# A change to a kernel

A Trainium2 kernel in raw Bass. Each change is traced through the code before it is run; then its result is given, and at the end why.

## The inputs

From the reference program:

~~~python
D_MODEL = 1024
BATCH = 1
SEQ = 256
DEPTH = 2
GRID_W = 64
CTX_LEN = 256
N_MIXERS = 2
N_A_LAYERS = (DEPTH + 1) // 2
N_B_LAYERS = DEPTH // 2
D_FF = 2816
N_MOD = 9
EPS = 1e-6
ROPE_BASE = 10000.0
Q_BLOCK = 128
NEG_INF = -1e30
A_HEADS = 8
A_HEAD_DIM = 64
A_V_DIM = 2 * A_HEAD_DIM
A_QKV_COLS = 3 * A_HEADS * A_V_DIM
A_WIDTH = A_HEADS * A_V_DIM
B_Q_HEADS = 16
B_KV_HEADS = 4
B_HEAD_DIM = 64
B_GROUP = B_Q_HEADS // B_KV_HEADS
B_QKV_COLS = (B_Q_HEADS + 2 * B_KV_HEADS) * B_HEAD_DIM
B_WIDTH = B_Q_HEADS * B_HEAD_DIM
WINDOW = 128
BAND_BLOCK = 128
N_BRANCH = 4
A_HEADS_2 = 4
A_HEAD_DIM_2 = 128
A_WIDTH_2 = A_HEADS_2 * A_HEAD_DIM_2
IDX_HEADS = 4
IDX_DIM = 64
TOPK_MAX = 256
CB_WIDTH = 512
CB_CONV = 31
CC_WIDTH = 512
CC_CONV = 3
SB_HEADS = 4
SB_HEAD_DIM = 128
SB_WIDTH = SB_HEADS * SB_HEAD_DIM
FFN_CONV = 3
ROPE_THETA = 500000.0
ROT_FRACTION_DIV = 4
BLOCK_Q = 128
NORM_EPS = 1e-6
N_IN = sum(SPLIT_SIZES)
_drawn_inputs = setup_inputs
def setup_inputs(seed=0):
    out = dict(first_inputs(seed))
    for name, value in second_inputs(seed + 1).items():
        if name != "x":
            out[name + "_2"] = value
    return out
def setup_inputs(seed=0):
    import zlib
    import numpy as np
    out = dict(_drawn_inputs(seed))
    spreads = {}
    factors = {'b_q_gain': 6.836,
     'b_k_gain': 6.495,
     'b_sink': 8.0,
     'g_qa_2': 7.305,
     'g_ka_2': 6.951,
     'g_kidx_2': 3.006,
     'cb_conv_b_2': 2.858,
     'cb_ln_b_2': 5.791}
    for name, (base, spread) in spreads.items():
        noise = np.random.default_rng([zlib.crc32(name.encode()), seed]).standard_normal(out[name].shape)
        drawn = base * np.exp(spread * noise) if base else spread * noise
        out[name] = __import__('jax').numpy.asarray(drawn.astype(out[name].dtype))
    for name, factor in factors.items():
        out[name] = (out[name] * factor).astype(out[name].dtype)
    return out
~~~

## The kernel

This version passes the check below. Parts that the changes do not touch are left out, as marked.

~~~python
import math
from collections import Counter
import numpy as np
import concourse.bass as bass
from concourse import mybir
from concourse.alu_op_type import AluOpType as ALU
F32 = mybir.dt.float32
F32R = mybir.dt.float32r
I32 = mybir.dt.int32
ACT = mybir.ActivationFunctionType
AX = mybir.AxisListType.X
P = 128
D = 1024
KC = D // P
SEQ = 256
CTX = 256
BOTH = SEQ + CTX
DEPTH = 2
D_FF = 2816
PARTS = (slice(0, SEQ), slice(SEQ, BOTH))
FC = D_FF // P
HALF = FC // 2
# ... lines 23 to 42 left out
RING = 3
RAWS = 4
SLOT = KC * 2 * P
# ... lines 46 to 86 left out
    half = HD // 4
# ... lines 88 to 91 left out
    for to, of, n in axial_swaps():
# ... lines 93 to 136 left out
        half = rot // 2
# ... lines 138 to 146 left out
    def __init__(self, name, n, kc, cols, src, by, dmas=1, first=0):
        self.name, self.n, self.kc, self.cols, self.src, self.by = name, n, kc, cols, src, by
        self.dmas, self.first = dmas, first
class Unit:
    def __init__(self, run, j):
        self.run, self.j, self.at = run, j, run.first + j
        self.t0 = run.t0 + j
        self.slot = self.t0 % RING
        self.low = self.t0 % RAWS
        self.count = self.t0 + 1
        self.out = run.f0 + j + 1
def build(nc, x_t, vecs, consts, positions, cond_rows, ada_first, ada_t, pre_wi, pre_wo, post_wi, post_wo, a_w_qkv, a_w_o, b_w_qkv, b_w_o,
# ... lines 159 to 169 left out
    unit_done, hi_ready, lo_ready = (nc.alloc_semaphore(n) for n in ("unit_done", "hi_ready", "lo_ready"))
    stages, counts = [], {}
    units, psum_users, program, ada_units, chunks = [], [], [], [], []
    turns, turns_landed = {}, [0, 0]
    class Stage:
        def __init__(self, kind, run=None, N=SEQ, h=None, name=None, l=None, gate=None, gain=None, waits=(), x=None, ready=None,
                     after=None, mod=None, layer=None, which=None, wi=None, wo=None, dim=None, dest=None, ch0=0, rot=None, cos=None,
                     sin=None, tiles=None, items=(), scale=None, v=None, out=None, per=None,
                     pair=None, i=None, filler=None, steps=(), conv=None, next=None, early=0, runs=(), beside=(), late=(), pos=0, ahead=None):
            self.late, self.behind, self.angles, self.taps = late, None, None, None
            self.pos, self.select, self.centre, self.late_from = pos, None, None, None
            self.tail = stages[-1] if stages and stages[-1].kind == "heads" else None
            self.opens = stages[-1] if stages and stages[-1].kind == "norm" else None
            self.deferred, self.raw, self.again = None, False, None
            self.leads = None
            self.beside, self.ahead, self.follows, self.begun = beside, ahead, None, 0
            self.kind, self.run, self.N, self.h, self.name, self.l, self.x = kind, run, N, h, name, l, x
            self.gate, self.gain, self.waits, self.ready, self.after, self.mod = gate, gain, waits, ready, after, mod
            self.layer, self.which, self.wi, self.wo, self.pair = layer, which, wi, wo, pair
            self.dim, self.dest, self.ch0, self.rot, self.cos, self.sin = dim, dest, ch0, rot, cos, sin
# ... lines 190 to 195 stand in the diff
            for name, n in events.items():
                counts[name] = counts.get(name, 0) + n
            return self
    def add(run, filler=()):
        run.t0 = len(units)
        units.extend((run, j) for j in range(run.n))
        run.free = "psum_read_" + run.by
        run.f0 = counts.get(run.free, 0)
        psum_users.extend((run.free, run.f0 + j + 1) for j in range(run.n))
        counts[run.free] = run.f0 + run.n
        for j in range(run.n):
            program.extend(("chunk", a.first + k) for a, k in share_of(filler, j, run.n))
# ... lines 208 to 212 left out
    def ada(which):
        run = Run("ada", len(which) * PER_MOD, ADA_K, ADA_COLS, ada_src, None)
        run.t0 = 0
        ada_units.extend((run, j) for j in range(run.n))
        s = Stage("ada", layer=0, which=which, run=run)
# ... lines 218 to 231 left out
        return s.takes(ada_done=run.n, ada_rows=2 * len(which), ada_turned=len(which), mods_summed=len(which),
                       mods_ready=sum(w in (1, 2, 4, 7, 8) for w in which))
    def mods(layer, which):
        s = Stage("mods", layer=layer, which=which)
        s.first = len(chunks)
        s.steps = [(w, c) for w in which for c in range(KC)]
        chunks.extend((layer, w * KC + c) for w, c in s.steps)
        return s.takes(dot_done=2 * len(s.steps), mods_kept=len(which), mods_ready=sum(w in (1, 2, 4, 7, 8) for w in which))
# ... lines 240 to 244 left out
    def statistics(N, after):
        s = Stage("statistics", N=N, after=after)
        s.parts = PARTS if after is not None and N == BOTH else (slice(0, N),)
        per = 0 if after is None else after.run.cols // P
        sums = KC + 2 * per * (len(s.parts) - 1)
        return s.takes(squares_ready=sums, square_added=sums, square_summed=len(s.parts), log_ready=len(s.parts),
                       rstd_ready=len(s.parts), lat_done=len(s.parts) - 1 and 2, lat_kept=len(s.parts) - 1 and 2)
    def norm(N, after, mod=None, gain=None, before="ffn_in", raw=False):
# ... lines 253 to 256 left out
        s.takes(h_lo=n, h_hi_act=n)
# ... lines 258 to 270 left out
    def ffn(N, wi, wo, gate, fills=((), (), (), ())):
        for half in range(2):
            filler = [mods(layer, which) for layer, which in fills[2 * half]]
            wi_run = add(Run("wi", HALF, KC, 2 * P, two_of(wi, half * HALF * P, wi, D_FF + half * HALF * P), "dve", 2), filler)
            first = Stage("ffn_in", N=N, run=wi_run, h=norms[-1], filler=filler).takes(silu_ready=HALF, act_hi=HALF, act_lo=HALF)
# ... lines 276 to 279 left out
    def head_units(run, N, dim, dest, ch0, rot, cos, sin, gain, name=None):
# ... lines 281 to 290 left out
        u.takes(head_tables=1 if gain and rot else 0, head_kept=n, head_squares=n if dim else 0, head_sums=n if dim else 0,
                head_log=n if dim else 0, head_rstd=n if dim else 0, head_rotated=n if rot else 0, head_cos=n, head_summed=n, head_done=n)
# ... lines 293 to 295 left out
    def plan_layer0():
        first = statistics(BOTH, None)
        ada(range(0, 2)).first = first
        program.append(("begin", 0))
        norm(BOTH, None, mod=(0, 0))
        x = ffn(BOTH, pre_wi[0], pre_wo[0], (0, 2), fills=([(0, range(2, 4))], [(0, range(4, 5))], [(0, range(5, 8))], []))
        norm(BOTH, x, mod=(0, 1), before="heads")
# ... lines 303 to 309 left out
        s.takes(scores_ready=2 * NI, score_max=NI, neg_max=NI, probs_ready=2 * NI, prob_sums=NI,
                prob2_scaled=NI, attn_ready=NI, attn_turned=NI, turned_copied=NI, out_head=A_HEADS, out_kept=A_HEADS,
                lam_step=4, lam_exp=1, out_squares=A_HEADS, out_sums=A_HEADS, out_log=A_HEADS, out_rstd=A_HEADS, out_full=A_HEADS, out_hi=A_HEADS, out_ready=A_HEADS)
        run = add(Run("dwo", 4, KC, 2 * P, cols_of(a_w_o[0], 0, 2 * P), "dve"))
        x = Stage("proj", run=run, N=BOTH, gate=(0, 5), x="h", ready=("out_ready", s.b["out_ready"]))
        x.begun, s.before = KC - 1, x
        norm(BOTH, x, mod=(0, 2))
        return ffn(BOTH, post_wi[0], post_wo[0], (0, 8),
                   fills=([(0, range(8, 9)), (1, range(0, 1))], [(1, range(1, 2))], [(1, range(2, 5))], []))
    def plan_layer1(x):
        norm(BOTH, x, mod=(1, 0))
        x = ffn(BOTH, pre_wi[1], pre_wo[1], (1, 2), fills=([(1, range(5, 7))], [], [(1, range(7, 9))], []))
        norm(BOTH, x, mod=(1, 1), before="heads")
# ... lines 323 to 330 left out
        s.takes(s_tables=3, s_scores=n, s_max=n, s_neg=n, s_shift=n, s_probs=2 * n, s_sink=n, s_total=n,
                s_rcp=n, s_attn=2 * n, s_turned=2 * n, s_copied=2 * n, s_chunk=n // 2, s_hi=n // 2, s_out=n // 2)
        run = add(Run("gwo", 4, KC, 2 * P, cols_of(b_w_o[0], 0, 2 * P), "dve"))
        x = Stage("proj", run=run, N=SEQ, gate=(1, 5), x="h", ready=("s_out", s.b["s_out"]))
        norm(SEQ, x, mod=(1, 2))
        first = len(stages)
# ... lines 337 to 340 left out
    def plan_second(l, x):
# ... lines 342 to 348 left out
        g.takes(glu_sig=4, glu_kept=2, conv_pad=1, conv_first=2 * CB_TAPS, conv_steps=CB_TAPS, conv_steps_product=CB_TAPS - 1)
# ... lines 350 to 353 left out
        c.takes(cc_gate=4, cc_pad=1, cc_steps=CC_TAPS, cc_steps_product=CC_TAPS - 1, cc_full=4, cc_hi=4, cc_out=4)
# ... lines 355 to 367 left out
        sel.takes(iw_turned=1, iw_kept=1, idx_scores=nt, idx_relu=2 * nt, idx_sum=nt * HEADS2, top_steps=nt * 22, sel_mask=nt)
# ... lines 369 to 372 left out
        def gates_of(i, first=0, n=4):
            return add(Run("gate", n, KC, 2 * P, cols_of(w, OFF["gate"] + i * D + first * 2 * P, 2 * P), "act", first=first))
        def branch_of(i, wo, first=0, n=4):
# ... lines 376 to 386 left out
        a.takes(s_scores=HEADS2, s_masked=HEADS2, s_neg=HEADS2, s_probs=nt * HEADS2, s_rcp=HEADS2, s_attn=nt * HEADS2,
                s_turned=HEADS2, s_copied=HEADS2, s_chunk=HEADS2, s_hi=HEADS2, s_out=HEADS2)
# ... lines 389 to 396 left out
        oc = Stage("branch", run=whole_branch_of(w_oc), x="oc", pos=1, l=l, late=(oc_gates, od_gates),
                   waits=[("cc_out", c.b["cc_out"] + 4), (od_gates.run.free, od_gates.run.f0 + 2)]).takes(merged=4, late_gates=4, gated_half=2)
        ob_gates = Stage("gates", run=gates_of(1), i=1, pos=3, l=l, h=h, waits=[(oc.run.free, oc.run.f0 + 2)])
        od = Stage("branch", run=whole_branch_of(w_od), x="od", pos=2, l=l, waits=[("od_out", t.b["od_out"] + HEADS2)]).takes(merged=4, gated_half=2)
# ... lines 401 to 403 left out
        n.takes(ln_sum=1, ln_mean=1, ln_mid=4, ln_sq=4, ln_var=1, ln_log=1, ln_rstd=1, ln_out=4, ln_act=4, ln_hi=4, ob_out=4)
# ... lines 405 to 407 left out
        for st, per, at_most in ((g, 2, 4), (c, 2, 12), (q_heads, 1, 2), (v, 1, 2), (a, 1, 4), (ob_gates, 4, CB_TAPS)):
# ... lines 409 to 413 left out
        run = add(Run("merge", 4, KC, 2 * P, cols_of(w_merge[l], 0, 2 * P), "dve"))
        x = Stage("proj", run=run, N=SEQ, x="h", ready=("m_lo", m.b["m_lo"]))
        norm(SEQ, x, gain=f"g_ffn{l}", before="conv_in", raw=True)
        for half in range(2):
            wi_run = add(Run("wi", HALF, KC, 2 * P, two_of(w_gate[l], half * HALF * P, w_up[l], half * HALF * P), "dve", 2))
            f = Stage("conv_in", run=wi_run, l=l, i=half, h=norms[-1], x="raw")
            f.takes(cin_pad=1, gated=HALF, tap0=HALF, tap1=HALF, tap2=HALF, silu_ready=HALF, act_hi=HALF, act_lo=HALF)
            wo_run = add(Run("wd", KC, HALF, P, cols_of(w_down[l], 0, P, half * HALF, HALF), "dve"))
            x = Stage("proj", run=wo_run, N=SEQ, x="act", ready=("act_lo", f.b["act_lo"]))
# ... lines 423 to 428 left out
    def place(name, shape, where=None, dt=F32):
        n = 1
        for d in shape:
            n *= d
        if where is None:
            where = at[0]
            at[0] += (n * 4 + 63) // 64 * 64
        t = nc.alloc_sbuf_tensor_at(name, [P, n], dt, offset=where)
        return t[:, :] if len(shape) == 1 else t[:, :].rearrange("p (a n) -> p a n", a=shape[0])
    raw = [place(f"raw{i}", (SLOT,)) for i in range(RAWS)]
    w_lo = [place(f"w_lo{i}", (SLOT,), base + i * SLOT * 4, F32R) for i in range(RAWS)]
    w_hi = [place(f"w_hi{i}", (SLOT,), dt=F32R) for i in range(RING)]
    chunk_at = at[0]
    chunk_w = [place(f"chunk_w{i}", (D,)) for i in range(2)]
    cond_all = place("cond_all", (2, D))
# ... lines 444 to 449 stand in the diff
    stats = place("stats", (64,))
    pos_i = place("pos_i", (1, SEQ), chunk_at, I32)
    rot_gain = place("rot_gain", (2, P))
    ident_r = place("ident_r", (P,), chunk_at + SEQ * 4, F32R)
    band_r = place("band_r", (2 * SEQ,), chunk_at + SEQ * 4 + P * 4, F32R)
    arena = at[0]
    ARENA = 48 * 1024
# ... lines 457 to 462 stand in the diff
    branch = {n: tuple(over(f"{n}_{half}", 16 + 8 * i + 4 * k, (4, SEQ), F32R) for k, half in enumerate(("hi", "lo")))
              for i, n in enumerate(("oa", "ob", "oc", "od"))}
    turned_qk, turned_gk = place("turned_qk", (4, SEQ), chunk_at), over("turned_gk", 20, (4, SEQ))
    cb_in, cb_sum = place("cb_in", (4, SEQ + CB_TAPS - 1), chunk_at), over("cb_sum", 28, (4, SEQ))
    cc_b, cc_sum = over("cc_b", 32, (4, SEQ)), over("cc_sum", 36, (4, SEQ))
    cb_product, cc_product = over("cb_product", 36, (4, SEQ)), place("cc_product", (4, SEQ), chunk_at + 5 * 1024)
    cc_in = over("cc_in", 40, (4, SEQ + CC_TAPS - 1))
    iq, ik, iw_sb = over("iq", 44.25, (2, SEQ)), over("ik", 46.25, (1, SEQ)), over("iw_sb", 47.25, (2, HEADS2))
    iw_rows = over("iw_rows", 24, (SEQ,))
    spare = [place(f"spare{i}", (KC, BOTH), h_at + i * KC * BOTH * 4)[:, :, SEQ:BOTH] for i in range(2)]
    sqk, aq, ak = spare[0], spare[1][:, 0:4, :], spare[1][:, 4:8, :]
    merged = spare[1]
    raw_hi, raw_lo = h_hi[:, :, SEQ:BOTH], h_lo[:, :, SEQ:BOTH]
# ... lines 476 to 478 left out
    def tmp(name, at_kb, shape, dt=F32):
        return place(name, shape, temp + int(at_kb * 1024), dt)
# ... lines 481 to 503 left out
    ps = [nc.alloc_psum_tensor(f"ps{i}", [P, 2, 512], F32) for i in range(RING)]
# ... lines 505 to 523 left out
    S = {name: nc.alloc_semaphore(name) for name in counts}
    pos_landed = nc.alloc_semaphore("pos_landed")
    turn_landed = [nc.alloc_semaphore(f"turn_landed{i}") for i in range(2)]
    x_landed, vec_landed, early_landed, con_landed, out_stored, cond_cleared, cond_ready, cond_landed, cond_all_ready = (
        nc.alloc_semaphore(n) for n in ("x_landed", "vec_landed", "early_landed", "con_landed", "out_stored", "cond_cleared",
# ... lines 529 to 531 left out
    for kind, n in program:
# ... lines 533 to 543 left out
    for i, (kind, n) in enumerate(whole_loads):
        per_slot[i % RAWS] += 16 * (units[n] if kind == "unit" else ada_units[n])[0].dmas
# ... lines 546 to 549 left out
    def raw_of(kind, n):
        i = n if kind == "ada" else len(ada_units) + n
        return raw[i % RAWS], landed_sem[i % RAWS], landed[i]
    def next_split(u):
        return Unit(*split_unit(u.t0 + 2)) if u.t0 + 2 < len(units) else None
    def split_unit(t):
        run, j = units[t]
        return run, j
    BUF = dict(qk=qk, gq=gq, gk=gk, aq=aq, ak=ak, iq=iq, ik=ik)
    VALUES = dict(v=v_lat, gv=gv)
    XS_VALUES = dict(av=0, sv=4)
    def values_of(name, k, cols):
        if name in VALUES:
            return VALUES[name][:, k, cols]
        at_col = SEQ + cols.start % SEQ
# ... lines 565 to 570 stand in the diff
        two, nm = 2 * ((s.b["head_done"] + i) % 2), s.run.cols // P
        return (turned_qk if s.dest == "qk" else turned_gk)[:, two:two + nm, :]
    def oa_of(chunk):
        return tuple(t[:, chunk, 0:SEQ] for t in branch["oa"])
    def waits_of(eng, s):
        for name, count in s.waits:
            eng.wait_ge(S[name], count)
    block = nc.Block()
    with block:
        @block.sync
        def _(sp):
            def turn(t):
                s, j, _ = turns[t]
                g = s.b["head_done"] + j
                two, nm = 2 * (g % 2), s.run.cols // P
# ... lines 586 to 589 left out
                for to, of, n in axial_swaps():
                    sp.dma_start(o[to:to + n], kept[of:of + n, two:two + nm, 0:SEQ]).then_inc(turn_landed[g % 2], 16)
            sp.dma_start(vec_sb, vecs[:, :]).then_inc(vec_landed, 16)
            sp.dma_start(con_sb[:, 0:EARLY_CON], consts[:, 0:EARLY_CON]).then_inc(early_landed, 16)
            sp.dma_start(xs, x_t.rearrange("(c p) n -> p c n", p=P)).then_inc(x_landed, 16)
            for kind, n in loads:
                if kind == "chunk":
                    layer, at_f = chunks[n]
                    if n >= 2:
                        sp.wait_ge(S["dot_done"], 2 * n - 2)
                    sp.dma_start(chunk_w[n % 2], ada_t[layer][at_f * P:(at_f + 1) * P, :]).then_inc(chunk_landed[n % 2], 16)
                    continue
                if kind == "unit" and n >= RAWS:
                    sp.wait_ge(unit_done, n - RAWS + 1)
# ... lines 604 to 607 left out
                if (kind, n) == ("unit", positions_at):
                    sp.wait_ge(S["dot_done"], 2 * len(chunks))
# ... lines 610 to 615 left out
                for c0, src in run.src(j):
                    sp.dma_start(dst[:, :, c0:c0 + src.shape[2]], src).then_inc(landing, 16)
                if (kind, n) == ("unit", 2):
# ... lines 619 to 621 left out
            sp.dma_start(out.rearrange("(c p) n -> p c n", p=P), xs[:, :, 0:SEQ]).then_inc(out_stored, 16)
            sp.wait_ge(out_stored, 16)
        @block.tensor
        def _(pe):
            def open_unit(u, half=None):
                pe.wait_ge(lo_ready if half is None else half, u.count)
                if u.t0 >= RING:
                    free, count = psum_users[u.t0 - RING]
                    pe.wait_ge(S[free], count)
            def weights(buf, u, k, m0, width):
                at_k = k * u.run.cols + m0
                return buf[:, at_k:at_k + width]
            def products(u, x, tok, k, m, o=None):
                o = ps[u.slot][:, m, tok] if o is None else o
                hi = weights(w_hi[u.slot], u, k, m * P, P)
                x_hi, x_lo = x
# ... lines 638 to 643 stand in the diff
                    open_unit(u)
                first = ready is not None and u.j == 0
                blocks = range(run.cols // P)
                for k, m in [(k, m) for k in range(begun, run.kc) for m in blocks] if first else [(k, m) for m in blocks for k in range(run.kc)]:
                    if first and m == 0:
                        pe.wait_ge(S[ready[0]], ready[1] + k + 1)
                    last = products(u, x, slice(0, N), k, m)
                last.then_inc(unit_done, 1)
            def part(u, x, tok, ready=None, between=None):
                blocks = range(u.run.cols // P)
                for k in range(u.run.kc):
                    if ready is not None:
                        pe.wait_ge(S[ready[0]], ready[1] + k + 1)
                    for m in blocks:
                        last = products(u, x, tok, k, m)
# ... lines 659 to 661 left out
            def rounded_first(u, x, tok, between=None):
                blocks = range(u.run.cols // P)
                open_unit(u, hi_ready)
                for k in range(KC):
                    for m in blocks:
                        o, hi = ps[u.slot][:, m, tok], weights(w_hi[u.slot], u, k, m * P, P)
# ... lines 668 to 677 left out
            def square_sums(st, p):
                tok = st.parts[p]
                per = 0 if st.after is None else st.after.run.cols // P
                pe.wait_ge(S["square_added"], st.b["square_added"] + KC + 2 * per * p)
# ... lines 682 to 684 left out
            def first_opening(u, v, x, name, count):
                blocks, (lat, ctx) = range(u.run.cols // P), PARTS
                def by_hi(w, k):
                    for m in blocks:
                        o, hi = ps[w.slot][:, m, lat], weights(w_hi[w.slot], w, k, m * P, P)
# ... lines 690 to 709 left out
                for k in range(KC):
                    pe.wait_ge(S[name], count + KC + k + 1)
                    for w in (u, v):
                        for m in blocks:
                            last = products(w, x, ctx, k, m)
                        if k == KC - 1:
                            last.then_inc(unit_done, 1)
            def opening(s, x):
# ... lines 718 to 723 left out
                if s.N == BOTH:
# ... lines 725 to 728 left out
                    part(u, x, PARTS[1], (name, count + KC)).then_inc(unit_done, 1)
                    part(v, x, PARTS[1]).then_inc(unit_done, 1)
                    return
                if norm.deferred is not None:
                    open_unit(u)
                    part(u, x, PARTS[0], (name, count)).then_inc(unit_done, 1)
                    rounded_first(v, x, PARTS[0], (1, norm.st, 1)).then_inc(unit_done, 1)
                    return
                open_unit(u)
                if norm.raw:
                    part(u, x, PARTS[0], (name, count)).then_inc(unit_done, 1)
                    square_sums(norm.st, 0)
                    open_unit(v)
                    part(v, x, PARTS[0]).then_inc(unit_done, 1)
# ... lines 743 to 745 left out
                def with_low(k):
                    pe.wait_ge(S[name], count + k + 1)
                    for w in (u, v):
# ... lines 749 to 751 left out
                        if k == KC - 1:
                            last.then_inc(unit_done, 1)
# ... lines 754 to 763 left out
            def ending(s, x):
# ... lines 765 to 769 left out
                apart(u, x, 1, s.next.st).then_inc(unit_done, 1)
                apart(v, x, 1).then_inc(unit_done, 1)
# ... lines 772 to 778 left out
            def beside(s, n, m):
                st, u = s.beside[n]
                run = u.run
                x_hi, x_lo = x_of(st)
# ... lines 783 to 789 left out
                for k in range(run.kc):
                    hi = weights(w_hi[u.slot], u, k, m * P, P)
                    if chunked:
                        pe.wait_ge(S[st.ready[0]], st.ready[1] + k + 1)
# ... lines 794 to 796 left out
                if m == 1:
                    last.then_inc(unit_done, 1)
# ... lines 799 to 801 left out
            def ada_step(s, k):
                kind, j, bank_i, before = s.steps[k]
# ... lines 804 to 834 left out
            def dense_run(s):
                ready = s.h[:2] if s.again is not None else s.h if s.ready is None else s.ready
                x, start, end = x_of(s), 0, s.run.n
                waits_of(pe, s)
                if s.opens is not None:
                    opening(s, x)
                    start = 2
                if s.again is not None:
                    x, start = (h_hi, h_lo), 3
                    third = Unit(s.run, 2)
                    open_unit(third)
                    part(third, x, PARTS[0], ready).then_inc(unit_done, 1)
                if s.next is not None and len(s.next.parts) == 2:
                    end -= 2
                if s.x == "act" and s.N == SEQ:
# ... lines 850 to 856 stand in the diff
                    keep_awake(8)
                    square_sums(s.next.st, 0)
                    keep_awake(10)
            def shared_last(s, x, ready):
                two, last = (Unit(s.run, 0), Unit(s.run, 1)), s.run.kc - 1
                for u in two:
                    open_unit(u)
# ... lines 864 to 873 stand in the diff
                ready = s.h[0], s.h[1] + (KC if N < s.h[2].N or N == BOTH else 0)
                if s.opens is not None:
                    opening(s, (h_hi, h_lo))
                for j in range(run.n):
                    if s.opens is None or j >= 2:
                        dense(Unit(run, j), N, (h_hi, h_lo), ready)
                    if j:
                        head_products(s, j - 1)
                    elif s.tail:
                        head_products(s.tail, s.tail.run.n - 1)
            def head_products(s, i):
                run, N, b = s.run, s.N, s.b
                nm = run.cols // P
                two = 2 * ((b["head_done"] + i) % 2)
                if s.dim:
# ... lines 889 to 893 left out
                    ones = con("blocks" if s.dim == HD else "ones")
# ... lines 895 to 906 left out
            def values(s):
                run = s.run
                for j in range(run.n):
# ... lines 910 to 916 left out
                    for i in range(s.tiles):
# ... lines 918 to 922 left out
                        for k in range(KC):
                            hi, lo = weights(w_hi[u.slot], u, k, 0, run.cols), weights(w_lo[u.low], u, k, 0, run.cols)
# ... lines 925 to 934 left out
                    last.then_inc(unit_done, 1)
# ... lines 936 to 948 left out
            def diff(s):
# ... lines 950 to 986 left out
                u, ready = Unit(s.before.run, 0), s.before.ready
                open_unit(u)
                pe.wait_ge(S["probs_ready"], b["probs_ready"] + 2 * NI)
                for k in range(s.before.begun):
                    pe.wait_ge(S[ready[0]], ready[1] + k + 1)
# ... lines 992 to 1085 left out
            def iw(s):
# ... lines 1087 to 1089 left out
                for k in range(KC):
                    hi, lo = weights(w_hi[u.slot], u, k, 0, HEADS2), weights(w_lo[u.low], u, k, 0, HEADS2)
# ... lines 1092 to 1094 left out
                last.then_inc(unit_done, 1)
# ... lines 1096 to 1188 left out
            def branch_out(s):
                def weigh(u):
                    x, k4 = x_of(s), range(u.run.kc)
                    first = s.ready is not None and u.j == 0
                    open_unit(u)
                    order = [(k, m) for k in k4 for m in (0, 2)] + [(k, m) for m in (1, 3) for k in k4]
                    for k, m in order if first else [(k, m) for m in range(4) for k in k4]:
                        if first and m == 0:
                            pe.wait_ge(S[s.ready[0]], s.ready[1] + k + 1)
                        last = products(u, x, PARTS[0], k, m, ps[u.slot][:, m // 2, m % 2 * SEQ:(m % 2 + 1) * SEQ])
                    last.then_inc(unit_done, 1)
# ... lines 1200 to 1208 left out
        def _(act):
# ... lines 1210 to 1214 left out
            def split(u):
# ... lines 1216 to 1220 left out
                if u.t0 >= RING:
                    act.wait_ge(unit_done, u.count - RING)
                nc.scalar.copy(w_hi[u.slot][:, 0:n], whole[:, 0:n]).then_inc(hi_ready, 1)
# ... lines 1224 to 1227 left out
            def gate_out(s, u, products, function):
                act.wait_ge(unit_done, u.count)
# ... lines 1230 to 1246 left out
            def squares(st, chunks, tok, name, count):
                b = st.b["square_added"]
                for c in chunks:
# ... lines 1250 to 1252 left out
                    nc.scalar.activation(sq[:, c % 4, tok], xs[:, c, tok], ACT.Square, scale=D ** -0.5).then_inc(S["squares_ready"], 1)
            def raw_highs(s, chunks, name, count):
                act.wait_ge(S[name], count)
                for c in chunks:
                    nc.scalar.activation(raw_hi[:, c, :], xs[:, c, 0:SEQ], ACT.Identity, scale=vec(s.gain, c)).then_inc(S["h_hi_act"], 1)
# ... lines 1258 to 1261 left out
            def statistics(s):
# ... lines 1263 to 1267 left out
                for c in range(KC):
                    if c >= 4:
                        act.wait_ge(S["square_added"], b + c - 3)
                    nc.scalar.activation(sq[:, c % 4, :], xs[:, c, :], ACT.Square, scale=D ** -0.5).then_inc(S["squares_ready"], 1)
# ... lines 1272 to 1278 left out
            def rounded(s, p, c):
# ... lines 1280 to 1282 left out
                if s.mod is None:
                    nc.scalar.copy(h_hi[:, c, tok], src).then_inc(S["h_hi_act"], 1)
                    return
                layer, which = s.mod
                nc.scalar.activation(h_hi[:, c, tok], src, ACT.Identity,
                                     bias=mod_sb[layer][:, 3 * which * KC + c, p:p + 1]).then_inc(S["h_hi_act"], 1)
# ... lines 1289 to 1303 left out
            def proj(s):
# ... lines 1305 to 1308 left out
                st, per = norm.st, run.cols // P
                two = len(norm.parts) == 2
# ... lines 1311 to 1349 left out
            def ffn_in(s):
                N, b, run = s.N, s.b, s.run
                def silu(u):
# ... lines 1353 to 1355 left out
                    act.wait_ge(unit_done, u.count)
                    if u.j >= RING:
                        act.wait_ge(S["act_lo"], u.j + (b["act_lo"] + 1 - RING))
# ... lines 1359 to 1363 left out
            def heads(s):
# ... lines 1365 to 1368 left out
                for j in range(run.n):
                    u = Unit(run, j)
                    split_ahead(u)
                    act.wait_ge(unit_done, u.count)
# ... lines 1373 to 1375 left out
                    two = slice(2 * (g % 2), 2 * (g % 2) + nm)
                    nc.scalar.copy(kept[:, two, 0:N], ps[u.slot][:, 0:nm, 0:N]).then_inc(S["head_kept"], 1)
# ... lines 1378 to 1399 left out
            def values(s):
                run = s.run
                for j in range(run.n):
# ... lines 1403 to 1413 left out
                    act.wait_ge(unit_done, u.count)
# ... lines 1415 to 1479 left out
            def soft(s):
# ... lines 1481 to 1493 left out
                def gate(n):
# ... lines 1495 to 1531 left out
            def iw(s):
                u = Unit(s.run, 0)
                split_ahead(u)
                act.wait_ge(unit_done, u.count)
                nc.scalar.copy(iw_rows[0:HEADS2, :], ps[u.slot][0:HEADS2, 0, 0:SEQ]).then_inc(S[s.run.free], 1)
# ... lines 1537 to 1544 left out
            def glu(s):
# ... lines 1546 to 1550 left out
                def gate(u):
                    split_ahead(u)
                    act.wait_ge(unit_done, u.count)
                    if u.j >= RING:
                        act.wait_ge(S["glu_kept"], b["glu_kept"] + u.j - RING + 1)
                    nc.scalar.activation(sil[:, u.j % RING, 0:SEQ], ps[u.slot][:, 1, 0:SEQ], ACT.Sigmoid).then_inc(S["glu_sig"], 1)
# ... lines 1557 to 1567 left out
            def cc(s):
                b = s.b
                def first(u):
                    split_ahead(u)
                    act.wait_ge(unit_done, u.count)
# ... lines 1573 to 1577 left out
                    nc.scalar.copy(sil[:, u.j % RING, 0:SEQ], ps[u.slot][:, 0, 0:SEQ]).then_inc(S["cc_gate"], 1)
                def outer(u):
                    split_ahead(u)
                    act.wait_ge(unit_done, u.count)
                    nc.scalar.copy(cc_b[:, 2 * u.j:2 * u.j + 2, :], ps[u.slot][:, :, 0:SEQ]).then_inc(S[s.run.free], 1)
                sweep(act, s.pair, first)
                sweep(act, s.run, outer)
            def plain(s):
# ... lines 1586 to 1588 left out
                for j in range(s.run.n):
                    u = Unit(s.run, j)
                    split_ahead(u)
                    act.wait_ge(unit_done, u.count)
                    nc.scalar.copy(sqk[:, 2 * u.j:2 * u.j + 2, :], ps[u.slot][:, :, 0:SEQ]).then_inc(S[s.run.free], 1)
                    if j < 2:
                        index_relu(sel, j)
            def stick(s):
# ... lines 1597 to 1620 left out
                def gate(n):
# ... lines 1622 to 1686 left out
            def merged_hi(s, j):
                for c in (2 * j, 2 * j + 1):
                    act.wait_ge(S["merged"], s.ready[1] + j + 1)
                    nc.scalar.copy(h_hi[:, c, 0:SEQ], merged[:, c, :]).then_inc(S["m_hi"], 1)
# ... lines 1691 to 1706 left out
            def conv_in(s):
                b, run = s.b, s.run
                def keep(u):
# ... lines 1710 to 1715 left out
                    if u.j >= RING:
                        act.wait_ge(S["act_lo"], u.j + (b["act_lo"] + 1 - RING))
# ... lines 1718 to 1732 left out
        def _(dve):
# ... lines 1734 to 1755 left out
            def add_whole_branch(s, u):
                b, run = s.b, s.run
                dve.wait_ge(unit_done, u.count)
                for half in range(2):
                    two = slice(4 * u.j + 2 * half, 4 * u.j + 2 * half + 2)
# ... lines 1761 to 1769 left out
                    nc.vector.tensor_tensor(merged[:, two, :], merged[:, two, :], gated_t, ALU.add).then_inc(S["merged"], 1)
                    dve.wait_ge(S["merged"], b["merged"] + 2 * u.j + half + 1)
            def add_branch(s, u, products):
                b, run = s.b, s.run
                dve.wait_ge(unit_done, u.count)
                two = slice(2 * u.at, 2 * u.at + 2)
                o = merged[:, two, :] if s.pos == 0 else gated_t
                gate = gates_sb[:, s.pos % 2 * KC + 2 * u.at:s.pos % 2 * KC + 2 * u.at + 2, :]
                nc.vector.tensor_tensor(o, gate, products, ALU.mult).then_inc(S[run.free], 1)
# ... lines 1779 to 1781 left out
                else:
                    nc.vector.tensor_tensor(merged[:, two, :], merged[:, two, :], gated_t, ALU.add).then_inc(S["merged"], 1)
                    dve.wait_ge(S["merged"], b["merged"] + u.j + 1)
            def halves(o, src, hi_signal, lo_signal, count):
                hi, lo = o
                nc.vector.tensor_copy(hi, src).then_inc(S[hi_signal], 1)
                dve.wait_ge(S[hi_signal], count)
                nc.vector.tensor_tensor(lo, src, hi.bitcast(F32), ALU.subtract).then_inc(S[lo_signal], 1)
# ... lines 1790 to 1806 left out
            def dots(s, k):
                which, c = s.steps[k]
# ... lines 1809 to 1813 left out
                for st in range(2):
                    if n:
                        dve.wait_ge(S["dot_done"], 2 * n + st - 1)
                    nc.vector.scalar_tensor_tensor(dot_t[st], chunk_w[n % 2], 1.0, cond_all[:, st, :], ALU.mult, ALU.mult,
                                                         accum_out=mod_sb[s.layer][:, at_f, st:st + 1]).then_inc(S["dot_done"], 1)
# ... lines 1819 to 1844 left out
            def scale(s, p, c):
                tok, at_c = s.parts[p], p * KC + c
                if c >= RING:
                    dve.wait_ge(S["h_lo"], s.b["h_lo"] + at_c - RING + 1)
# ... lines 1849 to 1858 left out
            def remainder(s, p, c):
                tok, at_c = s.parts[p], p * KC + c
                dve.wait_ge(S["h_hi_act"], s.b["h_hi_act"] + at_c + 1)
                src, hi = full[:, c % RING, tok], h_hi[:, c, tok].bitcast(F32)
                if s.mod is None:
                    ins = nc.vector.tensor_tensor(h_lo[:, c, tok], src, hi, ALU.subtract)
                else:
                    shift = mod_sb[s.mod[0]][:, 3 * s.mod[1] * KC + c, p:p + 1]
                    ins = nc.vector.scalar_tensor_tensor(h_lo[:, c, tok], src, shift, hi, ALU.add, ALU.subtract)
                ins.then_inc(S["h_lo"], 1)
# ... lines 1869 to 1876 left out
                            scale(s, p, c)
                        if c >= 2:
                            remainder(s, p, c - 2)
                    if p == 0:
                        split(Unit(*units[0]))
                        split(Unit(*units[1]))
            def proj(s):
                run, norm = s.run, s.next
                per = run.cols // P
                if s.gate is not None:
# ... lines 1887 to 1893 stand in the diff
                    layer, which = s.gate
                    for m in range(per):
                        c = u.j * per + m
                        for tok in toks:
                            st = tok.start // SEQ
                            o = ps[u.slot][:, m, tok] if len(toks) == s.N // SEQ else ps[u.slot][:, st, m * SEQ:(m + 1) * SEQ]
                            last = nc.vector.scalar_tensor_tensor(xs[:, c, tok], o,
                                                                  mod_sb[layer][:, which * KC + c, st:st + 1], xs[:, c, tok],
                                                                  ALU.mult, ALU.add)
                    return last
                def whole(u):
                    dve.wait_ge(unit_done, u.count)
                    add_on(u, PARTS[:s.N // SEQ]).then_inc(S[run.free], 1)
                def earlier(j):
                    if norm is not None and j:
                        add_squares(norm.st, range((j - 1) * per, j * per), slice(0, s.N), (j - 1) * per)
                        if norm.raw:
                            raw_lows(j - 1)
                def raw_lows(j):
                    for c in range(j * per, (j + 1) * per):
                        dve.wait_ge(S["h_hi_act"], norm.b["h_hi_act"] + c + 1)
                        nc.vector.scalar_tensor_tensor(raw_lo[:, c, :], xs[:, c, 0:SEQ], vec(norm.gain, c), raw_hi[:, c, :].bitcast(F32),
                                                       ALU.mult, ALU.subtract).then_inc(S["h_lo"], 1)
                two = norm is not None and len(norm.parts) == 2
# ... lines 1918 to 1957 left out
                for c in range(KC + 2):
# ... lines 1959 to 1962 left out
                    if c == turn_u:
                        dve.wait_ge(unit_done, u.count)
                        add_on(u, ctx).then_inc(S[run.free], 1)
                    if c == turn_last:
                        dve.wait_ge(unit_done, last.count)
# ... lines 1968 to 1980 left out
            def ffn_in(s):
                N, b, run = s.N, s.b, s.run
                def gated(u):
                    split_ahead(u)
                    if s.filler and u.j == 0:
                        dve.wait_ge(S["h_lo"], s.h[1] + KC * len(s.h[2].parts))
# ... lines 1987 to 1989 left out
                    nc.vector.tensor_tensor(sil[:, r, 0:N], sil[:, r, 0:N], ps[u.slot][:, 1, 0:N], ALU.mult).then_inc(S[run.free], 1)
                    dve.wait_ge(S[run.free], u.out)
                    nc.vector.tensor_copy(act_hi[:, bass.ds(u.j, 1), 0:N].rearrange("p c n -> p (c n)"),
                                          sil[:, r, 0:N]).then_inc(S["act_hi"], 1)
                    if s.angles is not None:
                        if u.j == 0:
                            dve.wait_ge(S["h_lo"], s.h[1] + KC * len(s.h[2].parts))
                        angle_steps(u.j)
                sweep(dve, run, gated)
            def heads(s):
# ... lines 2000 to 2006 left out
                for i in range(run.n):
# ... lines 2008 to 2013 left out
                    two = 2 * ((b["head_done"] + i) % 2)
# ... lines 2015 to 2041 left out
            def turned(s, i):
                run, N, b = s.run, s.N, s.b
                nm, u = run.cols // P, Unit(run, i)
                two = 2 * ((b["head_done"] + i) % 2)
# ... lines 2046 to 2074 left out
            def diff(s):
# ... lines 2076 to 2102 left out
                def head_out(i):
                    h, step = divmod(i - 10, 4)
                    if step == 0 and 0 <= h < A_HEADS:
# ... lines 2106 to 2109 left out
                        nc.vector.tensor_copy(h_hi[:, h, :], qk[:, h, :]).then_inc(S["out_hi"], 1)
# ... lines 2111 to 2331 left out
            def glu(s):
                run, again = s.run, s.again
                def scaled_out(u):
                    dve.wait_ge(unit_done, u.count)
# ... lines 2336 to 2369 left out
            def conv_taps(s, i):
                    if s.taps is None:
                        return
                    conv, first, share, end = s.taps
# ... lines 2374 to 2487 left out
            def conv_in(s):
# ... lines 2489 to 2493 left out
                def taps(u):
# ... lines 2495 to 2499 left out
                    dve.wait_ge(unit_done, u.count)
# ... lines 2501 to 2520 left out
                    nc.vector.tensor_copy(act_hi[:, bass.ds(u.j, 1), 0:SEQ].rearrange("p c n -> p (c n)"),
                                          sil[:, r, 0:SEQ]).then_inc(S["act_hi"], 1)
# ... lines 2523 to 2531 left out
        def _(pool):
            def rest(o, whole, hi, signal):
                nc.gpsimd.tensor_tensor(o, whole, hi.bitcast(F32), ALU.subtract).then_inc(S[signal], 1)
            def act_lows(s):
                N, b = s.N, s.b
                def lows(u):
                    pool.wait_ge(S["act_hi"], u.j + (b["act_hi"] + 1))
                    o, hi = (t[:, bass.ds(u.j, 1), 0:N].rearrange("p c n -> p (c n)") for t in (act_lo, act_hi))
# ... lines 2540 to 2570 left out
            def cc(s):
# ... lines 2572 to 2577 left out
                for c in range(4):
                    pool.wait_ge(S["cc_steps"], b["cc_steps"] + CC_TAPS)
                    hi, lo = (t[:, c, :] for t in branch["oc"])
                    nc.gpsimd.tensor_tensor(cc_sum[:, c, :], cc_sum[:, c, :], cc_b[:, c, :], ALU.mult).then_inc(S["cc_full"], 1)
                    pool.wait_ge(S["cc_full"], b["cc_full"] + c + 1)
                    nc.gpsimd.tensor_copy(hi, cc_sum[:, c, :]).then_inc(S["cc_hi"], 1)
                    pool.wait_ge(S["cc_hi"], b["cc_hi"] + c + 1)
                    rest(lo, cc_sum[:, c, :], hi, "cc_out")
            def layernorm(s):
                for c in range(4):
                    pool.wait_ge(S["ln_hi"], s.b["ln_hi"] + c + 1)
                    hi, lo = (t[:, c, :] for t in branch["ob"])
# ... lines 2590 to 2662 left out
~~~

## The check

Each version is built for the chip and then run in the instruction-level simulator with its race detector on. The run must end, and the outputs must be finite and agree with the reference within bounds. A version can fail by a data race, a semaphore race, a deadlock, NaN or inf, wrong values, a read of memory that it has not written, or a refusal by the build. The simulator fills memory that was never written with NaN and refuses most reads of bytes that still belong to an earlier tile.

## Change 1, to the kernel above

~~~diff
--- before.py
+++ after.py
@@ -190,6 +190,8 @@
             self.tiles, self.items, self.scale, self.v, self.i = tiles, items, scale, v, i
             self.out, self.per, self.filler, self.runs, self.steps, self.conv, self.next, self.early = out, per, filler, runs, steps, conv, next, early
             self.b = Counter(counts)
+            if kind == "proj" and N == SEQ:
+                self.takes(half_added=run.n - 1)
             if kind != "mods":
                 stages.append(self)
         def takes(self, **events):
@@ -444,6 +446,7 @@
     xs = place("xs", (KC, BOTH))
     h_at = at[0]
     h_hi, h_lo = place("h_hi", (KC, BOTH), dt=F32R), place("h_lo", (KC, BOTH), dt=F32R)
+    h_both = place("h_both", (2 * KC, BOTH), h_at, F32R)
     vec_sb, con_sb = place("vec_sb", (N_VEC,)), place("con_sb", (N_CON,))
     mod_sb = [place(f"mod_sb{i}", (MODC, 2)) for i in range(DEPTH)]
     cond = place("cond", (KC, 32))
@@ -457,6 +460,7 @@
     def over(name, at_kb, shape, dt=F32):
         return place(name, shape, arena + int(at_kb * 1024), dt)
     act_hi, act_lo = over("act_hi", 0, (HALF, BOTH), F32R), over("act_lo", 22, (HALF, BOTH), F32R)
+    act_both = over("act_both", 0, (2 * HALF, BOTH), F32R)
     qk, v_lat = over("qk", 0, (2 * KC, BOTH)), over("v_lat", 32, (4, D))
     gq, gk, gv = over("gq", 0, (KC, SEQ)), over("gk", 8, (2, BOTH)), over("gv", 16, (4, B_KV_HEADS * HD))
     gates_sb = over("gates_sb", 0, (2 * KC, SEQ))
@@ -565,6 +569,8 @@
         return xs[:, XS_VALUES[name] + 2 * k + cols.start // SEQ, at_col:at_col + cols.stop - cols.start]
     def x_of(s):
         return dict(h=(h_hi, h_lo), raw=(raw_hi, raw_lo), act=(act_hi, act_lo), **branch)[s.x or "h"]
+    def beside_halves(s, j):
+        return s.kind == "proj" and s.N == SEQ and j < s.run.n - 1
     def dest_of(s, ch):
         return BUF[s.dest][:, s.ch0 + ch, :]
     def turned_of(s, i):
@@ -638,6 +644,27 @@
                 pe.matmul(o, hi, x_hi[:, k, tok], start=k == 0, stop=False)
                 pe.matmul(o, hi, x_lo[:, k, tok], start=False, stop=False)
                 return pe.matmul(o, weights(w_lo[u.low], u, k, m * P, P), x_hi[:, k, tok], start=False, stop=k == u.run.kc - 1)
+            def whole_products(u, s, k, m):
+                n = u.run.kc
+                both, x_hi = (act_both, act_hi) if s.x == "act" else (h_both, h_hi)
+                two = both[:, k:k + both.shape[1] // 2 + 1:both.shape[1] // 2, 0:SEQ]
+                hi, lo = weights(w_hi[u.slot], u, k, m * P, P), weights(w_lo[u.low], u, k, m * P, P)
+                if not k:
+                    pe.matmul(ps[u.slot][:, m, :], hi, two, start=True, stop=False)
+                last = pe.matmul(ps[u.slot][:, m, 0:SEQ], lo, x_hi[:, k, 0:SEQ], start=False, stop=False)
+                if k:
+                    last = pe.matmul(ps[u.slot][:, m, :], hi, two, start=False, stop=k == n - 1)
+                return last
+            def projected(s, u, x, k, m):
+                return whole_products(u, s, k, m) if beside_halves(s, u.j) else products(u, x, PARTS[0], k, m)
+            def projection(s, u, x, ready):
+                open_unit(u)
+                first, blocks = ready is not None and u.j == 0, range(u.run.cols // P)
+                for k, m in [(k, m) for k in range(u.run.kc) for m in blocks] if first else [(k, m) for m in blocks for k in range(u.run.kc)]:
+                    if first and m == 0:
+                        pe.wait_ge(S[ready[0]], ready[1] + k + 1)
+                    last = projected(s, u, x, k, m)
+                last.then_inc(unit_done, 1)
             def dense(u, N, x, ready=None, begun=0):
                 run = u.run
                 if not begun:
@@ -850,7 +877,10 @@
                     shared_last(s, x, ready)
                     start = 2
                 for j in range(start, end):
-                    dense(Unit(s.run, j), s.N, x, ready, s.begun if not j else 0)
+                    if s.kind == "proj" and s.N == SEQ:
+                        projection(s, Unit(s.run, j), x, ready)
+                    else:
+                        dense(Unit(s.run, j), s.N, x, ready, s.begun if not j else 0)
                 if end < s.run.n:
                     ending(s, x)
                 elif s.next is not None and not s.next.raw:
@@ -864,10 +894,10 @@
                     for k in range(last):
                         if u.j == 0:
                             pe.wait_ge(S[ready[0]], ready[1] + k + 1)
-                        products(u, x, PARTS[0], k, 0)
+                        projected(s, u, x, k, 0)
                 pe.wait_ge(S[ready[0]], ready[1] + last + 1)
                 for u in two:
-                    products(u, x, PARTS[0], last, 0).then_inc(unit_done, 1)
+                    projected(s, u, x, last, 0).then_inc(unit_done, 1)
             def heads(s):
                 run, N = s.run, s.N
                 pe.wait_ge(con_landed, 16)
@@ -1887,7 +1917,26 @@
                     if s.b["mods_kept"]:
                         dve.wait_ge(S["mods_kept"], s.b["mods_kept"] - sum(len(a.which) for a in s.filler or ()))
                     dve.wait_ge(S["mods_ready"], s.b["mods_ready"] - sum(w in (1, 2, 4, 7, 8) for a in s.filler or () for w in a.which))
+                def add_halves(u):
+                    chunks = slice(u.j * per, (u.j + 1) * per)
+                    for half, tok in enumerate(PARTS):
+                        if half:
+                            dve.wait_ge(S["half_added"], s.b["half_added"] + u.j + 1)
+                        if s.gate is None:
+                            last = nc.vector.tensor_tensor(xs[:, chunks, 0:SEQ], ps[u.slot][:, 0:per, tok], xs[:, chunks, 0:SEQ], ALU.add)
+                        else:
+                            layer, which = s.gate
+                            for m in range(per):
+                                c = u.j * per + m
+                                last = nc.vector.scalar_tensor_tensor(xs[:, c, 0:SEQ], ps[u.slot][:, m, tok],
+                                                                      mod_sb[layer][:, which * KC + c, 0:1], xs[:, c, 0:SEQ],
+                                                                      ALU.mult, ALU.add)
+                        if not half:
+                            last.then_inc(S["half_added"], 1)
+                    return last
                 def add_on(u, toks):
+                    if beside_halves(s, u.j):
+                        return add_halves(u)
                     if s.gate is None:
                         xc = xs[:, u.j * per:(u.j + 1) * per, 0:SEQ]
                         return nc.vector.tensor_tensor(xc, ps[u.slot][:, 0:per, 0:SEQ], xc, ALU.add)
~~~

### Trace

1. Hunks in order.
   - `Stage.__init__`: a `proj` with `N == SEQ` takes `half_added=run.n - 1`.
   - `h_both` is placed over `h_hi`/`h_lo` at `h_at`.
   - `act_both` is placed at arena offset 0, over `act_hi`/`act_lo`.
   - `beside_halves` selects every unit of such a stage but the last.
   - The tensor block gains `whole_products`, `projected` and `projection`, which use both 512-column halves of a `ps` bank.
   - `dense_run` calls `projection` for these stages.
   - `shared_last` calls `projected`.
   - The vector engine's `proj` gains `add_halves`, which reads two PSUM halves and uses semaphore `half_added`.

2. Does the counter get its base before its own increments? `self.b = Counter(counts)` stands before `self.takes(half_added=run.n - 1)`, so `s.b["half_added"]` is the total of the earlier stages. For the first such stage, `gwo` (`n = 4`), the base is 0 and 3 increments are planned. The FFN output run that the printed `wd` line shows has `n = KC = 8`, so 7. `S` is built from `counts` after planning, so the name exists. `self.run` is set above the hunk, and `run` is a constructor argument that each printed `proj` passes.

3. Do the aliases cover the intended bytes? `h_hi` has 8 * 512 * 4 = 16384 bytes per partition, a multiple of 64, so `h_lo` follows directly and `h_both` with 16 rows covers both. `act_hi` has 11 * 512 * 4 = 22528 bytes, exactly 22 KiB, and `act_lo` is placed at 22, so `act_both` row 11 is `act_lo` row 0. Both `place` calls give a `where`, so `at[0]` does not move and no space is added. The bytes are written under the old names `h_hi`, `h_lo`, `act_hi` and `act_lo`; the aliases share physical addresses and dtype F32R, as `spare` already shares the address of `h_hi`.

4. Slice bounds. For `h_both` the slice is `k:k + 9:8`: k=0 gives rows 0 and 8, k=3 gives 3 and 11, k=7 gives 7 and 15 with stop 16. For `act_both` it is `k:k + 12:11`: k=0 gives 0 and 11, k=5 gives 5 and 16, k=10 gives 10 and 21 with stop 22. Each is in bounds. The column range is `0:SEQ`, so the operand has 2 * 256 = 512 moving columns, which is the limit per matmul that the Trainium skill's TensorE page gives. The steps of 4096 and 5632 elements fit a 16-bit step and stay along the partition.

5. Is the output legal? `ps` is `[P, 2, 512]` F32, so `ps[u.slot][:, m, :]` is 2048 bytes, one bank. The moving pattern has free dims 2 by 256 against a flat 512 output; the counts agree. Whether the builder wants equal ranks is not printed, and no line shows a refusal.

6. Are the accumulation bits right? At k=0 the first matmul has `start=True` over all 512 columns. The low-weight product then adds to columns 0:256 with `start=False`. At k=1 the low product adds to 0:256, then the paired product adds to all 512. At k=7 (or 10) the paired product carries `stop=True`. The Trainium skill's PSUM page says a start clears the whole bank's bits over the written quadrants; there is one start per bank and group, and it writes every column. No column is read unwritten, and no second group's start falls in the bank. In `projection`, unit 0 runs k outside m, but m=0 and m=1 are different banks, so their open groups do not disturb each other.

7. Values. Columns 0:256 hold `w_hi*x_hi + w_lo*x_hi`, columns 256:512 hold `w_hi*x_lo`. Their sum is the three terms of `products`. `add_halves` adds both to `xs`, each scaled by the same `mod_sb[...][..., 0:1]` when gated; token part 0 used `st = 0` in the old code too. The last unit takes `products` and the old addition, both on `0:SEQ`. Producer and consumer share the predicate `beside_halves(s, u.j)`, so they cannot disagree on a unit.

8. Are waits lost on the tensor engine? `projection` keeps `open_unit` and, for `u.j == 0`, the wait `ready[1] + k + 1` before m=0 of each k. That wait covers both chunks, since the old `products` read `x_lo[:, k]` behind it as well. For `act`, the pool's low part follows `act_hi` of the same chunk, so `act_lo` covers both. `begun` is dropped for SEQ; the only printed nonzero assignment to a stage is `x.begun = KC - 1`, on layer 0's projection with `N=BOTH`, which still goes to `dense`.

9. `shared_last` loops k=0..9 on unit 0, then on unit 1, then k=10 on each after its wait. Both units have j < 7, so both are paired. Unit 1 reads chunks that unit 0 already waited for on this queue. At k=10 the returned instruction is the paired matmul, the unit's final one; matmuls complete in program order by the skill's TensorE page, so `unit_done` covers the earlier ones.

10. Vector-engine ordering. Unit j=0 of `gwo`, `per = 2`: two operations on chunks 0 and 1, the second incrementing `half_added` to b+1; then the wait for `b + 0 + 1`; then two more operations on the same chunks. Middle j=1 reaches b+2 and waits for it. Last paired j=2 reaches b+3 and waits for it. For `wd`, j=6 reaches b+7. Is the first chunk covered by a signal attached to the second operation? The skill calls this queue strict FIFO and warns that an unsignalled read-after-write can be stale; here a semaphore wait stands between the halves. The old `add_on` likewise let its last operation's signal cover both chunks for ACT's squares. The first half closes behind that wait.

11. Can the PSUM slot be freed early? `add_halves` returns the last operation of the second half, and `whole` attaches `S[run.free]` there, so `open_unit` of the unit three later waits for both reads. First-half signals go to a separate semaphore, so `run.free` still advances by one per unit. Readers of `xs` wait on `run.free` and see the second addition.

12. Could columns 256:512 belong to somebody else during the stage? The old units already wrote columns 0:256 of the same banks. A concurrent engine access to the upper half would already have been a bank-and-quadrant conflict, since the skill counts disjoint columns of one bank as colliding. The targets of `keep_awake` and `square_sums` are left out, but both run after the units in program order.

13. Operands: each new vector instruction has one PSUM tensor and one SBUF tensor, with a per-partition scalar at most, and writes F32 to SBUF. For `wd`, `per = 1`, both sides are `[P, 1, 256]`; for `merge`, `[P, 2, 256]`. In place, input and output coincide exactly.

14. Forecast: no fault follows from the printed lines. The riskiest new access is the second read-modify-write of `xs`, closed by `dve.wait_ge(S["half_added"], s.b["half_added"] + u.j + 1)`. The residual doubt is the builder's treatment of the stepped two-row operand against a flat output. The version should pass.

Verdict before the run: it passes the check (chance of passing: 84 in 100).

### Result

The version read memory that it had not written, or went out of bounds.

~~~text
RuntimeError: Attempt to read data for sbuf tensor h_both_66 (id: 23) accessed memory that's potentially conflicting with
  - h_hi_64 (line 438, 
~~~

## Trying a fix

The message, cut after "line 438", refuses a read through `h_both_66` of bytes that conflict with `h_hi_64`. The change allocates `h_both` at `h_at`, on top of `h_hi` and `h_lo`, yet no line writes through that name: printed writes such as `nc.vector.tensor_copy(h_hi[:, h, :], ...)` use `h_hi`. `two = both[...]` in `whole_products` then reads `h_both` first, as the matmul operand. Step 3 took `spare` as precedent, but the printed uses of `spare` read it after writes under its own name. Writers and readers must share one allocation: make `h_both` the tensor and `h_hi`, `h_lo` views of it. Retargeting each writer would touch left-out lines. `act_both` over `act_hi` and `act_lo` has the same slip.

~~~diff
--- before.py
+++ after.py
@@ -446,6 +446,6 @@
     xs = place("xs", (KC, BOTH))
     h_at = at[0]
-    h_hi, h_lo = place("h_hi", (KC, BOTH), dt=F32R), place("h_lo", (KC, BOTH), dt=F32R)
-    h_both = place("h_both", (2 * KC, BOTH), h_at, F32R)
+    h_both = place("h_both", (2 * KC, BOTH), dt=F32R)
+    h_hi, h_lo = h_both[:, 0:KC, :], h_both[:, KC:2 * KC, :]
     vec_sb, con_sb = place("vec_sb", (N_VEC,)), place("con_sb", (N_CON,))
     mod_sb = [place(f"mod_sb{i}", (MODC, 2)) for i in range(DEPTH)]
@@ -460,6 +460,6 @@
     def over(name, at_kb, shape, dt=F32):
         return place(name, shape, arena + int(at_kb * 1024), dt)
-    act_hi, act_lo = over("act_hi", 0, (HALF, BOTH), F32R), over("act_lo", 22, (HALF, BOTH), F32R)
     act_both = over("act_both", 0, (2 * HALF, BOTH), F32R)
+    act_hi, act_lo = act_both[:, 0:HALF, :], act_both[:, HALF:2 * HALF, :]
     qk, v_lat = over("qk", 0, (2 * KC, BOTH)), over("v_lat", 32, (4, D))
     gq, gk, gv = over("gq", 0, (KC, SEQ)), over("gk", 8, (2, BOTH)), over("gv", 16, (4, B_KV_HEADS * HD))
~~~

Writes and paired reads now belong to one tensor in each pair. `h_both` takes 2 * 16384 = 32768 bytes, so `at[0]` ends where it did; `act_both` takes 44 KiB of the 48 KiB arena. Nested slices of placed views already occur in `spare`. Risks are a left-out line that needs `h_hi` as its own tensor, and a fault in the PSUM halves or `half_added` that the stopped run had not reached. A pass is likely. Chance of passing: 84 in 100.

The patched version passed the check.

The pass confirms that writes and paired reads through one tensor satisfy the check. The patch cuts nothing from the change: addresses and instructions stay as they were, so it quiets the ownership check, and the patched version was not run on a chip. The `act_both` edit was not tested alone.

## Why change 1 failed

By the check's text, the simulator refuses a read of bytes that still belong to an earlier tile, and `place` makes a new tensor on each call. Before the change each half was written and read through its own allocation or a slice of it. The bytes were right and the `ready` waits order the reads, so the refusal is the checker's ownership rule; the code points to no harm from the aliasing on a chip (not run).

The trace in hindsight. Step 3 went wrong. It said "The bytes are written under the old names `h_hi`, `h_lo`, `act_hi` and `act_lo`; the aliases share physical addresses" and closed on that, assuming that address and dtype decide what may be read. Asking which printed line writes `h_both` or `act_both` gives none, while `whole_products` reads both.

The comparison with `spare` was false support: `raw_hi, raw_lo`, the other reuse of those bytes, are slices of `h_hi` and `h_lo`, not new allocations, and `spare[0]` is written under its own name, as in `nc.scalar.copy(sqk[:, 2 * u.j:2 * u.j + 2, :], ...)`.

Step 14 named the second addition into `xs` as the riskiest access; the new reads through aliases were riskier, and its "no fault follows from the printed lines" is false for that reason.

Step 1 also misstates the layout when it speaks of "both 512-column halves of a `ps` bank". A bank holds 512 FP32 columns, as step 5 has it, and `whole_products` uses its two 256-column halves. The verdict did not rest on this.

Step 8's claim about chunk waits, and the bank and slice arithmetic of steps 4 to 6, stand.

To carry over. When a change places a new SBUF tensor over existing ones in order to read their bytes, check that the bytes are written under the new name; a slice of one allocation shares ownership, a second allocation at the same offset does not.
